# A change to a kernel

A Trainium2 kernel in Tile for eight cores. Each change is traced through the code before it is run; then its result is given, and at the end why.

## The inputs

From the reference program:

~~~python
D_MODEL = 1024
BATCH = 1
SEQ = 256
DEPTH = 1
CHUNK = 64
Q_BLOCK = 128
A_HEADS = 8
A_HEAD_DIM = 64
A_WIDTH = A_HEADS * A_HEAD_DIM
IDX_HEADS = 8
IDX_DIM = 64
IDX_TOPK_MAX = 256
B_HEADS = 4
B_QK_DIM = 64
B_V_DIM = 128
B_QK_WIDTH = B_HEADS * B_QK_DIM
B_WIDTH = B_HEADS * B_V_DIM
MIX_WIDTH = A_WIDTH + B_WIDTH
IN_WIDTH = 3 * A_WIDTH + IDX_HEADS * IDX_DIM + IDX_DIM + IDX_HEADS + 2 * B_QK_WIDTH + 2 * B_WIDTH
REL_BUCKETS = 32
REL_MAX_DIST = 128
N_EXPERTS = 32
TOP_K = 4
D_FF = 1024
SWIGLU_LIMIT = 7.0
SWIGLU_ALPHA = 1.702
ROPE_BASE = 10000.0
RMS_EPS = 1e-5
LN_EPS = 1e-6
kernel_name = "hybrid_dsa_retention_moe_block"
_drawn_inputs = setup_float32
def setup_float32(seed: int = 0) -> dict:
    key = jax.random.key(0)
    ks = jax.random.split(key, 16)
    f32 = jnp.float32
    def nrm(k, shape, scale):
        return jax.random.normal(k, shape, f32) * scale
    return {
        "x": nrm(ks[0], (BATCH, SEQ, D_MODEL), 1.0),
        "norm1_gain": 1.0 + nrm(ks[1], (DEPTH, D_MODEL), 0.02),
        "w_in": nrm(ks[2], (DEPTH, D_MODEL, IN_WIDTH), D_MODEL ** -0.5),
        "rel_bias": nrm(ks[3], (REL_BUCKETS, A_HEADS), 0.5),
        "idx_k_ln_gain": 1.0 + nrm(ks[4], (DEPTH, IDX_DIM), 0.02),
        "idx_k_ln_bias": nrm(ks[5], (DEPTH, IDX_DIM), 0.02),
        "ret_gn_gain": 1.0 + nrm(ks[6], (DEPTH, B_WIDTH), 0.02),
        "w_out": nrm(ks[7], (DEPTH, MIX_WIDTH, D_MODEL), MIX_WIDTH ** -0.5),
        "norm2_gain": 1.0 + nrm(ks[8], (DEPTH, D_MODEL), 0.02),
        "w_router": nrm(ks[9], (DEPTH, D_MODEL, N_EXPERTS), D_MODEL ** -0.5),
        "b_router": nrm(ks[10], (DEPTH, N_EXPERTS), 0.01),
        "w_mlp1": nrm(ks[11], (DEPTH, N_EXPERTS, D_MODEL, 2 * D_FF), D_MODEL ** -0.5),
        "b_mlp1": nrm(ks[12], (DEPTH, N_EXPERTS, 2 * D_FF), 0.01),
        "w_mlp2": nrm(ks[13], (DEPTH, N_EXPERTS, D_FF, D_MODEL), D_FF ** -0.5),
        "b_mlp2": nrm(ks[14], (DEPTH, N_EXPERTS, D_MODEL), 0.01),
        "final_gain": 1.0 + nrm(ks[15], (D_MODEL,), 0.02),
    }
def setup_float32(seed=0):
    import zlib
    import numpy as np
    out = dict(_drawn_inputs(seed))
    spreads = {}
    factors = {'b_mlp1': 8.0, 'b_mlp2': 8.0, 'final_gain': 2.863}
    for name, (base, spread) in spreads.items():
        noise = np.random.default_rng([zlib.crc32(name.encode()), seed]).standard_normal(out[name].shape)
        drawn = base * np.exp(spread * noise) if base else spread * noise
        out[name] = jnp.asarray(drawn.astype(out[name].dtype))
    for name, factor in factors.items():
        out[name] = (out[name] * factor).astype(out[name].dtype)
    return out
def setup_inputs():
    return {k: jnp.asarray(v).astype(jnp.bfloat16) for k, v in setup_float32(0).items()}
~~~

## The kernel

This version passes the check below. Parts that the changes do not touch are left out, as marked.

~~~python
from contextlib import ExitStack
import numpy as np
from concourse import mybir
import concourse.bass as bass
F16 = mybir.dt.float16
F32 = mybir.dt.float32
I32 = mybir.dt.int32
BF = mybir.dt.bfloat16
AF = mybir.ActivationFunctionType
OP = mybir.AluOpType
AX = mybir.AxisListType
CORES = ("core_a", "core_b", "hbm")
WINDOW = 1024
CAP = 64
GROUPS = [list(range(8))]
SYNC = mybir.DependencyInfo(mybir.DependencyClass.Sync, mybir.DependencyReason.DATA)
def input_shard_spec():
    return {
        "rel_bias": (None, CORES),
        "ret_gn_gain": (None, CORES),
        "w_out": (None, None, CORES),
        "w_router": (None, CORES, None),
        "w_mlp1": (None, CORES, None, None),
        "b_mlp1": (None, CORES, None),
        "w_mlp2": (None, CORES, None, None),
        "b_mlp2": (None, CORES, None),
    }
def _bucket(rel):
    n = abs(rel)
    b = 16 if rel > 0 else 0
    if n < 8:
        return b + n
    for i, lim in enumerate((12, 16, 23, 32, 46, 64, 91)):
        if n < lim:
            return b + 8 + i
    return b + 15
def _tables():
    inv = (1.0 / (np.float32(10000.0) ** np.linspace(0.0, 1.0, 32, dtype=np.float32))).astype(np.float32)
    ang = np.arange(256, dtype=np.float32)[:, None] * inv[None, :]
    cos = np.cos(ang).T
    sin = np.sin(ang).T
    rope = np.zeros((64, 256 + 256 + 64), np.float16)
# ... lines 43 to 55 left out
    sel = np.zeros((4, 4, 64), np.float16)
    for e in range(4):
        sel[e, e] = 1.0
    return rope, dec, hot, sel.reshape(4, 256)
def kernel(tc, ins, outs):
    nc = tc.nc
    V, S, G, PE = nc.vector, nc.scalar, nc.gpsimd, nc.tensor
    pid = nc.partition_id()
# ... lines 64 to 66 left out
    NOSYNC = mybir.DependencyInfo(mybir.DependencyClass.NoSync, mybir.DependencyReason.DATA)
    def behind(ins, first):
        tc.add_manual_dep(ins, first.name, NOSYNC, reason="issue order")
        return ins
# ... lines 71 to 75 left out
    w_in = ins["w_in"][0].rearrange("(k p) n -> p k n", p=128)
    x = ins["x"][0]
    def ev(i, out, in_, scale=None):
        if i % 2 == 0:
            if scale is None:
                V.tensor_copy(out, in_)
            else:
                V.tensor_scalar(out, in_, scale, None, OP.mult)
        else:
            if scale is None:
                S.activation(out, in_, AF.Copy)
            else:
                S.activation(out, in_, AF.Copy, scale=scale)
    with (
        tc.tile_pool(name="big", bufs=1) as big,
        tc.tile_pool(name="keep", bufs=1) as keep,
        tc.tile_pool(name="dr", bufs=1, space=bass.MemoryType.DRAM) as dr,
        ExitStack() as early_pools,
    ):
        ch = early_pools.enter_context(tc.tile_pool(name="ch", bufs=1))
        R0, R3 = 0, 32768 * 3 + 32768
        off = [R3]
        def early(shape, dt, name):
            n = int(np.prod(shape[1:])) * mybir.dt.size(dt)
            t = big.tile(shape, dt, name=name, offset=off[0])
            off[0] += (n + 31) // 32 * 32
            assert off[0] <= R3 + 32768, name
            return t
        xt = early([128, 2, 1024], BF, "xt")
        widx = early([128, 8, 64], BF, "widx")
        wkw = early([128, 8, 72], BF, "wkw")
        wqk = early([128, 8, 2, 2, 64], BF, "wqk")
        wv = early([128, 8, 4, 64], BF, "wv")
        hT = early([128, 8, 256], F16, "hT")
        oht = off[0]
        ht = early([128, 2, 1024], F16, "ht")
        off[0] = R3 + 24576
        mixall = early([128, 8, 256], F16, "mixall")
        qiT = early([64, 8, 192], F16, "qiT")
        stream = []
        def load(dst, src, size):
            i = nc.sync.dma_start(out=dst, in_=src)
            stream.append((i, size))
            tot = size
            for j in range(len(stream) - 2, -1, -1):
                tot += stream[j][1]
                if tot > WINDOW:
                    tc.add_manual_dep(i.ins, stream[j][0].ins.name, SYNC, reason="stream window")
                    break
        behind(S.preload_act_table_set("natural_log_exp_and_others").ins, pid_loads[mybir.EngineType.Activation])
        for t in range(2):
            nc.sync.dma_start(out=xt[:, t, :], in_=x.rearrange("(p t) d -> p t d", t=2)[:, t, :])
        prm = ch.tile([10, 128], BF, name="prm")
        S.dma_start(out=prm[0:8, :], in_=ins["norm1_gain"][0].rearrange("(k p) -> k p", p=128))
        S.dma_start(out=prm[8:9, :], in_=bass.AP(ins["idx_k_ln_gain"][:].tensor, 0, [[64, 1], [0, 2], [1, 64]]))
        S.dma_start(out=prm[9:10, :], in_=bass.AP(ins["idx_k_ln_bias"][:].tensor, 0, [[64, 1], [0, 2], [1, 64]]))
        i = S.dma_start(out=widx[:], in_=w_in[:, :, bass.ds(1536 + pid * 64, 64)])
        stream.append((i, 240))
        load(wkw[:], w_in[:, :, 2048:2120], 260)
        wo = ch.tile([128, 8, 128], BF, name="wo")
        load(wo[:], ins["w_out"][0].rearrange("(p b) d -> p b d", b=8), 256)
        behind(stream[-1][0].ins, pid_loads[mybir.EngineType.SP])
        for (m, j, base, st) in ((0, 0, 0, None), (1, 0, 512, None), (0, 1, 2120, 2), (1, 1, 2376, 2)):
            o = base + (pid * 64 if st is None else (pid // 2) * 64)
            load(wqk[:, :, m, j, :], w_in[:, :, bass.ds(o, 64)], 240)
        for j, o in enumerate((1024 + pid * 64, 2632 + pid * 64, 2632 + (pid // 2) * 128 + 64 - (pid % 2) * 64, 3144 + pid * 64)):
            load(wv[:, :, j, :], w_in[:, :, bass.ds(o, 64)], 240)
        cst = keep.tile([128, 448], F16, name="cst")
        ident, flip, tri, iota = (cst[:, 0:128], cst[:, 128:256], cst[:, 256:384], cst[:, 384:448])
        one = keep.tile([128, 128], F16, name="one")
        behind(G.memset(one[:], 1.0).ins, pid_loads[mybir.EngineType.Pool])
        G.affine_select(ident, one[:], [[1, 128]], OP.is_equal, 0.0, base=0, channel_multiplier=-1)
        G.affine_select(flip, one[:], [[1, 128]], OP.is_equal, 0.0, base=-127, channel_multiplier=1)
        G.affine_select(tri, one[:], [[1, 128]], OP.is_ge, 0.0, base=0, channel_multiplier=-1)
        G.iota(iota, [[1, 64]], base=1, channel_multiplier=0, allow_small_or_imprecise_dtypes=True)
        hot = ch.tile([32, 384], F16, name="hot")
        G.dma_start(out=hot[:], in_=hot_d[:, :])
        rb = ch.tile([32, 1], BF, name="rb")
        G.dma_start(out=rb[:], in_=ins["rel_bias"][:, :])
        rope = ch.tile([128, 576], F16, name="rope")
        G.dma_start(out=rope[64:128, :], in_=rope_d[:, :])
        gng = ch.tile([128, 64], BF, name="gng")
        G.dma_start(out=gng[:], in_=ins["ret_gn_gain"][0].partition_broadcast(128))
        dec = ch.tile([128, 256], F16, name="dec")
        G.dma_start(out=dec[:], in_=dec_d[bass.ds(pid // 2, 1)].rearrange("o p n -> p (o n)"))
        xs = ch.tile([128, 2, 128], BF, name="xs")
        G.tensor_copy(xs[:], xt[:, :, bass.ds(pid * 128, 128)])
        wr = ch.tile([128, 32], BF, name="wr")
        G.dma_start(out=wr[:], in_=ins["w_router"][0])
        br = keep.tile([128, 32], BF, name="br")
        G.dma_start(out=br[:], in_=ins["b_router"][0].partition_broadcast(128))
        b1 = keep.tile([4, 2048], BF, name="b1")
        G.dma_start(out=b1[:], in_=ins["b_mlp1"][0])
        prm2 = ch.tile([9, 128], BF, name="prm2")
        G.dma_start(out=prm2[0:8, :], in_=ins["norm2_gain"][0].rearrange("(k p) -> k p", p=128))
        G.dma_start(out=prm2[8:9, :], in_=ins["norm2_gain"][0].rearrange("(k p) -> k p", p=128)[bass.ds(pid, 1), :])
        b2 = keep.tile([4, 1024], BF, name="b2")
        G.dma_start(out=b2[:], in_=ins["b_mlp2"][0])
        sel = keep.tile([4, 256], F16, name="sel")
        G.dma_start(out=sel[:], in_=sel_d[:, :])
        PIECES = ((0, 512), (512, 256), (768, 256))
        selq = keep.tile([4, 128], F16, name="selq")
        G.affine_select(selq[:].rearrange("p (a b) -> p a b", b=4), one[0:4].rearrange("p (a b) -> p a b", b=4), [[0, 32], [1, 4]], OP.is_equal, 0.0, base=0, channel_multiplier=-1)
        fgq = keep.tile([4, 256], BF, name="fgq")
        gf = keep.tile([128, 256], F32, name="gf")
# ... lines 181 to 184 left out
        for e, o in ((0, 0), (1, 32768), (2, 98304)):
            t = big.tile([128, 8, 2048], BF, name=f"w1_{e}", offset=o)
            w1[e] = [t[:, :, 512 * n:512 * n + 512] for n in range(4)]
        for e, o in ((0, 65536), (1, 65536 + 16384), (2, 0), (3, 16384)):
            w2[e] = None
        def wsrc(name, e):
            return ins[name][0, e].rearrange("(k p) f -> p k f", p=128)
        def load_rows(dst, src, width, per):
            for k in range(0, 8, per):
                load(dst[:, k:k + per, :], src[:, k:k + per, :], per * width // 4)
        def load_halves(dst, src):
            for n in range(4):
                load_rows(dst[n], src[:, :, 512 * n:512 * n + 512], 512, 2)
        load_halves(w1[0], wsrc("w_mlp1", 0))
        load_halves(w1[1], wsrc("w_mlp1", 1))
        for e, o in ((0, 65536), (1, 65536 + 16384)):
            w2[e] = big.tile([128, 8, 1024], BF, name=f"w2_{e}", offset=o)
            load_rows(w2[e], wsrc("w_mlp2", e), 1024, 1)
        pin = tc.keep_in_program_order
        pkf = keep.tile([128, 2, 81], F32, name="pk")
        bb = keep.tile([128, 2, 2, 1024], BF, name="bb")
        pkall = keep.tile([128, 8, 162], F32, name="pkall")
        pk = pkf[:].bitcast(F16)
        with (
            tc.tile_pool(name="ps", bufs=8, space=bass.MemoryType.PSUM) as ps,
            tc.collective(replica_groups=GROUPS, shared_outs=[qiT[:], mixall[:], pkall[:]], sems=3) as cc,
        ):
            sem_q, sem_m, sem_p = cc.sems
            def bank(shape, dt, name):
                return ps.tile(shape, dt, name=name, tag="b")
            identb = ch.tile([128, 128], BF, name="identb")
            behind(V.tensor_copy(identb[:], ident).ins, pid_loads[mybir.EngineType.DVE])
            ep = ch.tile([128, 3], F32, name="ep")
            V.memset(ep[:, 2:3], 1.0)
            V.memset(ep[:, 0:1], 1e-5)
            V.memset(ep[:, 1:2], 1e-6)
            prmf = ch.tile([128, 10], F32, name="prmf")
            gn1f, lngf = prmf[:, 0:8], prmf[:, 8:10]
            prmf2 = keep.tile([128, 9], F32, name="prmf2")
            gn2f, gn2of = prmf2[:, 0:8], prmf2[:, 8:9]
            def warm(n, pool, after=None, **kw):
                if after is not None:
                    with tc.issue_after(after.ins):
                        warm(n, pool, **kw)
                    return
                pw = pool.tile([128, 512], F32, name="pw", **kw)
                for i in range(n):
                    PE.matmul(pw[:, 0:448], ident, cst[:], start=True, stop=True)
            warm(9, ps, tag="b")
            ss = ch.tile([128, 2], F32, name="ss")
            rs = ch.tile([128, 2], F32, name="rs")
# ... lines 236 to 253 left out
            qim = ch.tile([64, 192], F16, name="qim")
            kin = ch.tile([128, 2, 64], F16, name="kin")
            kiT = ch.tile([64, 256], F16, name="kiT")
            wi = ch.tile([128, 2, 8], F16, name="wi")
            kst = ch.tile([128, 2, 6], F32, name="kst")
            kmv = ch.tile([128, 2, 2], F32, name="kmv")
            krs = ch.tile([128, 2], F32, name="krs")
# ... lines 261 to 264 left out
            inc = cc.remote_dma_broadcast_einops(qiT[:], qim[:], remote_sem=sem_q, repeat="R p f -> S p R f")
            cc.wait_inc(sem_q, inc, acquire=[qiT[:]])
            pki = bank([128, 2, 72], F32, "pki")
            for t in range(2):
# ... lines 269 to 276 left out
            for t in range(2):
                V.tensor_scalar(kin[:, t, :], pki[:, t, 0:64], kmv[:, t, 0:1], krs[:, t:t + 1], OP.subtract, OP.mult)
            dwA = ch.tile([128, 8, 128], F16, name="dwA")
            dwB = big.tile([128, 8, 64], F16, name="dwB", offset=R3 + 2048)
            G.tensor_tensor(dwB[64:128], cst[64:128, 64:128].unsqueeze(1).to_broadcast([64, 8, 64]), wi[64:128, 0, :].unsqueeze(2).to_broadcast([64, 8, 64]), OP.mult)
            G.tensor_tensor(dwA[:], ident.unsqueeze(1).to_broadcast([128, 8, 128]), wi[:, 1, :].unsqueeze(2).to_broadcast([128, 8, 128]), OP.mult)
            qkT = ch.tile([128, 2, 256], F16, name="qkT")
            for m in range(2):
                pq = bank([128, 256], F32, "pqk")
                for k in range(8):
                    pin(PE.matmul(pq[:], wqk[:, k, m].rearrange("p a b -> p (a b)"), hT[:, k, :], start=k == 0, stop=k == 7))
                behind(S.activation(qkT[:, m, :], pq[:], AF.Copy, scale=0.125 if m == 0 else 1.0).ins, kex.ins)
            vt = ch.tile([128, 2, 192], F16, name="vt")
            gg = ch.tile([128, 2, 64], F32, name="gg")
            sg = ch.tile([128, 2, 64], F32, name="sg")
            pv = bank([128, 2, 256], F32, "pv")
            def values(t):
                for k in range(8):
                    pin(PE.matmul(pv[:, t, :], hT[:, k, 128 * t:128 * t + 128], wv[:, k].rearrange("p a b -> p (a b)"), start=k == 0, stop=k == 7))
            tk = bank([64, 256], F16, "tk")
            for t in range(2):
                pin(PE.transpose(tk[:, 128 * t:128 * t + 128], kin[:, t, :], ident))
            values(0)
            pu = bank([1, 384], F32, "pu")
            rbh = ch.tile([32, 1], F16, name="rbh")
            with tc.issue_after(nrm.ins):
                V.tensor_copy(rbh[:], rb[:])
            pin(PE.matmul(pu[:], rbh[:], hot[:], start=True, stop=True))
            us = ch.tile([1, 384], F16, name="us")
            V.tensor_copy(us[:], pu[:])
            ud = dr.tile([1, 384], F16, name="ud")
            G.dma_start(out=ud[:], in_=us[:])
            tf = ch.tile([128, 256], F16, name="tf")
            uda = ud[:]
            G.dma_start(out=tf[:], in_=bass.AP(uda.tensor, uda.offset, [[1, 128], [1, 256]]))
            S.activation(kiT[:], tk[:], AF.Identity, scale=lngf[0:64, 0:1], bias=lngf[0:64, 1:2])
            t1 = ch.tile([128, 512], F16, name="t1")
            G.tensor_tensor(t1[64:128, :].rearrange("p (a b) -> p a b", a=2), qkT[64:128], rope[64:128, 0:256].unsqueeze(1).to_broadcast([64, 2, 256]), OP.mult)
            rA = big.tile([128, 8, 256], F16, name="rA", offset=oht)
            rB = big.tile([128, 8, 128], F16, name="rB", offset=R3)
            for g2 in range(2):
                pd = bank([128, 4, 128], F32, "pdb")
                for j in range(4):
                    PE.matmul(pd[64:128, j, :], qiT[:, 4 * g2 + j, 0:64], kiT[:, 0:128], start=True, stop=True)
                if g2:
                    V.tensor_scalar(rB[64:128, 4 * g2:4 * g2 + 4, :], pd[64:128], 0.0, None, OP.max)
                else:
                    S.activation(rB[64:128, 4 * g2:4 * g2 + 4, :], pd[64:128], AF.Relu)
            for g2 in range(4):
                pd = bank([128, 2, 256], F32, "pd")
                for j in range(2):
                    PE.matmul(pd[:, j, :], qiT[:, 2 * g2 + j, 64:192], kiT[:], start=True, stop=True)
                dst = rA[:, 2 * g2:2 * g2 + 2, :]
                if g2 == 1:
                    V.tensor_scalar(dst, pd[:], 0.0, None, OP.max)
                else:
                    S.activation(dst, pd[:], AF.Relu)
            prt = bank([128, 512], F32, "prt")
            PE.matmul(prt[64:128, :], rope[64:128, 512:576], qkT[64:128].rearrange("p a b -> p (a b)"), start=True, stop=True)
            sB = bank([128, 128], F32, "sB")
            sA = bank([128, 256], F32, "sA")
            for h in range(8):
                PE.matmul(sB[64:128, :], dwB[64:128, h, :], rB[64:128, h, :], start=h == 0, stop=h == 7)
            for h in range(8):
                PE.matmul(sA[:], dwA[:, h, :], rA[:, h, :], start=h == 0, stop=h == 7)
            WA = ch.tile([128, 256], F32, name="WA")
            WB = ch.tile([128, 128], F32, name="WB")
            G.memset(WB[0:64, 0:64], -3e38)
            G.memset(WB[0:64, 64:128], -1e30)
            G.memset(WA[0:64, 192:256], -1e30)
            S.activation(WB[64:128, :], sB[64:128, :], AF.Copy)
            S.activation(WA[:, 0:192], sA[:, 0:192], AF.Copy)
            S.activation(WA[64:128, 192:256], sA[64:128, 192:256], AF.Copy)
            rq = ch.tile([128, 2, 256], F16, name="rq")
            t2 = big.tile([128, 512], F16, name="t2", offset=R3 + 3072)
            V.tensor_tensor(t2[64:128, :].rearrange("p (a b) -> p a b", a=2), prt[64:128, :].rearrange("p (a b) -> p a b", a=2), rope[64:128, 256:512].unsqueeze(1).to_broadcast([64, 2, 256]), OP.mult)
            V.tensor_tensor(rq[64:128].rearrange("p a b -> p (a b)"), t1[64:128, :], t2[64:128, :], OP.add)
            values(1)
            S.activation(vt[:], pv[:, :, 0:192], AF.Copy)
            S.activation(gg[:], pv[:, :, 192:256], AF.Copy)
            G.tensor_scalar(sg[:], gg[:], -80.0, None, OP.max)
            S.activation(sg[:], sg[:], AF.Exp, scale=-1.0)
            S.activation(sg[:], sg[:], AF.Ln, bias=ep[:, 2:3])
            S.activation(sg[:], sg[:], AF.Exp, scale=-1.0)
            G.tensor_tensor(gg[:], gg[:], sg[:], OP.mult)
            for t in range(2):
                G.tensor_tensor(gg[:, t, :], gg[:, t, :], gng[:], OP.mult)
            m8 = ch.tile([128, 16, 8], F32, name="m8")
            lg = ch.tile([128, 384], F32, name="lg")
            ex = ch.tile([128, 384], F16, name="ex")
            mx = ch.tile([128, 2], F32, name="mx")
            sm = ch.tile([128, 2], F32, name="sm")
            pl = bank([128, 384], F32, "pl")
            def probs(t, W, a, b):
                V.tensor_scalar(lg[:, a:b], W[:], -1e35, 1e30, OP.is_lt, OP.mult)
                V.scalar_tensor_tensor(lg[:, a:b], lg[:, a:b], -1e30, pl[:, a:b], OP.add, OP.add)
                V.tensor_reduce(mx[:, t:t + 1], lg[:, a:b], AX.X, OP.max, negate=True)
                S.activation(ex[:, a:b], lg[:, a:b], AF.Exp, bias=mx[:, t:t + 1], accum_out=sm[:, t:t + 1])
# ... lines 375 to 380 left out
            sT = ch.tile([128, 384], F16, name="sT")
            V.tensor_tensor(sT[:, 0:256], pst[:, 0:256], dec[:], OP.mult)
            V.tensor_tensor(sT[:, 256:384], pst[:, 256:384], dec[:, 0:128], OP.mult)
            py = bank([128, 2, 128], F32, "py")
            PE.matmul(py[:, 0, :], sT[:, 0:128], vt[:, 0, 64:192], start=True, stop=True)
            PE.matmul(py[:, 1, :], sT[:, 128:256], vt[:, 0, 64:192], start=True, stop=False)
            PE.matmul(py[:, 1, :], sT[:, 256:384], vt[:, 1, 64:192], start=False, stop=True)
            for it in range(4):
                V.max(m8[:, it, :], WA[:])
                V.match_replace(WA[:], m8[:, it, :], WA[:], -3e38)
            yst = ch.tile([128, 2, 6], F32, name="yst")
            ymv = ch.tile([128, 2, 2], F32, name="ymv")
            yrs = ch.tile([128, 2], F32, name="yrs")
            yn = ch.tile([128, 2, 64], F32, name="yn")
# ... lines 395 to 398 left out
            S.activation(yrs[:], yrs[:], AF.Exp, scale=-0.5)
            PE.matmul(pl[:, 0:128], qkT[0:64, 0, 0:128], qkT[0:64, 1, 0:128], start=True, stop=False)
            PE.matmul(pl[:, 0:128], flip, tf[:, 128:256], start=False, stop=True)
            PE.matmul(pl[:, 128:384], qkT[0:64, 0, 128:256], qkT[0:64, 1, :], start=True, stop=False)
            PE.matmul(pl[:, 128:384], flip, tf[:], start=False, stop=True)
            mt = ch.tile([128, 2, 128], F16, name="mt")
            for t in range(2):
                V.tensor_scalar(yn[:, t, :], py[:, t, 0:64], ymv[:, t, 0:1], yrs[:, t:t + 1], OP.subtract, OP.mult)
                G.tensor_tensor(mt[:, t, 64:128], yn[:, t, :], gg[:, t, :], OP.mult)
            probs(0, WB, 0, 128)
            pe_ = bank([128, 3, 128], F16, "peT")
            eT = ch.tile([128, 3, 128], F16, name="eT")
            po = bank([128, 2, 64], F32, "po")
            PE.transpose(pe_[:, 0, :], ex[:, 0:128], ident)
            S.activation(eT[:, 0, :], pe_[:, 0, :], AF.Copy)
            PE.matmul(po[:, 0, :], eT[:, 0, :], vt[:, 0, 0:64], start=True, stop=True)
            pprm2 = bank([128, 10], BF, "pprm2")
            PE.transpose(pprm2[:, 0:9], prm2[:], identb[0:9, 0:9])
            S.activation(prmf2[:], pprm2[:, 0:9], AF.Copy)
            wrg = ch.tile([128, 32], F16, name="wrg")
            G.tensor_scalar(wrg[:], wr[:], gn2of, None, OP.mult)
            for it in range(4, 8):
                V.max(m8[:, it, :], WA[:])
                V.match_replace(WA[:], m8[:, it, :], WA[:], -3e38)
            warm(6, ps, tag="b")
            probs(1, WA, 128, 384)
            V.reciprocal(sm[:], sm[:])
            for j in range(1, 3):
                PE.transpose(pe_[:, j, :], ex[:, 128 * j:128 * j + 128], ident)
            V.tensor_copy(eT[:, 1:3, :], pe_[:, 1:3, :])
            PE.matmul(po[:, 1, :], eT[:, 1, :], vt[:, 0, 0:64], start=True, stop=False)
            PE.matmul(po[:, 1, :], eT[:, 2, :], vt[:, 1, 0:64], start=False, stop=True)
            for t in range(2):
                V.tensor_scalar(mt[:, t, 0:64], po[:, t, :], sm[:, t:t + 1], None, OP.mult)
            pm = bank([128, 256], F16, "pm")
            for t in range(2):
                mm = PE.transpose(pm[:, 128 * t:128 * t + 128], mt[:, t, :], ident)
            mine = ch.tile([128, 256], F16, name="mine")
            V.tensor_copy(mine[:], pm[:])
            inc = 0
            for h in range(2):
                inc += cc.remote_dma_broadcast_einops(mixall[64 * h:64 * h + 64], mine[64 * h:64 * h + 64], remote_sem=sem_m, repeat="R (a b) f -> S (R a) b f", sizes={"b": 8})
            cc.wait_inc(sem_m, inc, acquire=[mixall[:]])
            with tc.issue_after(mm.ins):
                for i in range(8):
                    pb = bank([128, 512], F32, "pb")
                    PE.matmul(pb[:], sel[:, 128 * (i // 4):128 * (i // 4) + 128], b1[:, 512 * (i % 4):512 * (i % 4) + 512], start=True, stop=True)
                    ev(i, bb[:, i // 4, :, 256 * (i % 4):256 * (i % 4) + 256], pb[:].rearrange("p (f two) -> p two f", two=2))
                warm(4, ps, tag="b")
            px = bank([128, 2, 128], F32, "px")
            pxT = bank([128, 256], F32, "pxT")
            for t in range(2):
                for r in range(8):
                    PE.matmul(pxT[:, 128 * t:128 * t + 128], wo[:, r, :], mixall[:, r, t::2], start=r == 0, stop=False)
                PE.matmul(pxT[:, 128 * t:128 * t + 128], xs[:, t, :], identb[:], start=False, stop=True)
            for t in range(2):
                for r in range(8):
                    PE.matmul(px[:, t, :], mixall[:, r, t::2], wo[:, r, :], start=r == 0, stop=r == 7)
            x1T = ch.tile([128, 256], F16, name="x1T")
# ... lines 458 to 462 left out
            sq = ch.tile([128, 128], F32, name="sq")
# ... lines 464 to 466 left out
            inc = cc.remote_dma_broadcast_einops(pkall[:], pkf[:].rearrange("p t c -> p (t c)"), remote_sem=sem_p, repeat="R p f -> S p R f")
            cc.wait_inc(sem_p, inc, acquire=[pkall[:]])
            warm(26, ps, tag="b")
        early_pools.close()
        w1[3] = []
        for n in range(4):
            w1[3].append(big.tile([128, 8, 512], BF, name=f"w1_3_{n}", offset=R3 + 8192 * n)[:])
            for e in (2, 3):
                load_rows(w1[e][n], wsrc("w_mlp1", e)[:, :, 512 * n:512 * n + 512], 512, 2)
        with (
            tc.tile_pool(name="mo", bufs=1) as mo,
            tc.tile_pool(name="pz", bufs=1, space=bass.MemoryType.PSUM) as pz,
        ):
            po = [[pz.tile([128, 512], F32, name=f"po{t}{hf}", tag=f"po{t}{hf}") for hf in range(2)] for t in range(2)]
            id8 = mo.tile([128, 128], F16, name="id8")
# ... lines 482 to 487 left out
            red = mo.tile([128, 2, 33], F32, name="red")
            V.tensor_reduce(red[:, :, 0:32], pv4[:, :, :, 128:160].rearrange("p r t c -> p t c r"), AX.X, OP.add)
            V.tensor_reduce(red[:, :, 32], pvf[:, :, 80, :], AX.X, OP.add)
            ep2 = mo.tile([128, 1], F32, name="ep2")
            V.memset(ep2[:], 1e-5)
            rs2 = mo.tile([128, 2], F32, name="rs2")
            S.activation(rs2[:], red[:, :, 32], AF.Ln, scale=1.0 / 1024, bias=ep2[:])
            S.activation(rs2[:], rs2[:], AF.Exp, scale=-0.5)
            lo = mo.tile([128, 2, 32], F32, name="lo")
            for t in range(2):
                V.scalar_tensor_tensor(lo[:, t, :], red[:, t, 0:32], rs2[:, t:t + 1], br[:], OP.mult, OP.add)
            t8 = mo.tile([128, 2, 8], F32, name="t8")
            for t in range(2):
                V.max(t8[:, t, :], lo[:, t, :])
            msk = mo.tile([128, 2, 32], F32, name="msk")
            V.tensor_tensor(msk[:], lo[:], t8[:, :, 3:4].to_broadcast([128, 2, 32]), OP.is_ge)
            mown = mo.tile([128, 2, 4], F16, name="mown")
            V.tensor_copy(mown[:], msk[:, :, bass.ds(pid * 4, 4)])
            ppos = pz.tile([128, 2, 4], F32, name="ppos", tag="t")
# ... lines 507 to 510 left out
            pos = mo.tile([128, 2, 4], F32, name="pos")
            V.tensor_tensor(pos[:], ppos[:], mown[:], OP.mult)
            cnt = mo.tile([128, 1], F32, name="cnt")
            V.tensor_reduce(cnt[:], ppos[:, 1, :], AX.X, OP.max)
            cnti = mo.tile([128, 1], I32, name="cnti")
            V.tensor_copy(cnti[:], cnt[:])
            P = mo.tile([128, 2, 4, 64], F16, name="P")
# ... lines 518 to 520 left out
            ET = mybir.EngineType
            QS = [ET.PE, ET.DVE, ET.Activation, ET.Pool, ET.SP]
# ... lines 523 to 525 left out
            hg = mo.tile([128, 8, 256], F16, name="hg")
            for r2 in range(4):
                ph = pz.tile([128, 2, 256], F32, name="ph", tag=("z", "z", "y", "t")[r2], bufs=2 if r2 < 2 else 1)
# ... lines 529 to 537 left out
            ex4 = mo.tile([128, 2, 32], F32, name="ex4")
            nm = mo.tile([128, 2], F32, name="nm")
            V.tensor_scalar(nm[:], t8[:, :, 0], -1.0, None, OP.mult)
            gs = mo.tile([128, 2], F32, name="gs")
# ... lines 542 to 547 left out
            cmb = mo.tile([128, 2, 4], F32, name="cmb")
            for t in range(2):
                V.tensor_scalar(cmb[:, t, :], ex4[:, t, bass.ds(pid * 4, 4)], gs[:, t:t + 1], None, OP.mult)
            cmh = mo.tile([128, 2, 4], F16, name="cmh")
            V.tensor_copy(cmh[:], cmb[:])
            Pg = mo.tile([128, 2, 4, 64], F16, name="Pg")
# ... lines 554 to 556 left out
            pgT = mo.tile([128, 2, 2, 128], F16, name="pgT")
            pg = pz.tile([128, 2, 2, 128], F16, name="pg", tag="t")
# ... lines 559 to 562 left out
            cT = mo.tile([4, 2, 128], F16, name="cT")
            pc = pz.tile([4, 2, 128], F16, name="pc", tag="y")
# ... lines 565 to 568 left out
            def swiglu(z, dst, tmp=None, bias=None):
                zz = z[:].rearrange("p (f two) -> p f two", two=2)
                gl, ln, sg2 = tmp or [mo.tile([128, 256], F16, name=q, tag=q, bufs=2) for q in ("gl", "ln", "sg2")]
# ... lines 572 to 581 left out
            pgf = pz.tile([128, 256], F32, name="pgf", tag="t")
            PE.matmul(pgf[:], selq[:], fgq[:], start=True, stop=True)
            V.tensor_copy(gf[:], pgf[:])
            pa = pz.tile([128, 2, 2, 128], F16, name="pa", tag="t")
            def up(pr, between=None, before_turn=None):
                es = (2 * pr, 2 * pr + 1)
                act = mo.tile([128, 1024], F16, name="act", tag="act", bufs=2)
                aT = mo.tile([128, 8, 128], F16, name="aT", tag="aT", bufs=2)
                def turn(n):
                    for j in range(2):
                        PE.transpose(pa[:, n % 2, j, :], act[:, 256 * n + 128 * j:256 * n + 128 * j + 128], ident)
                    ev(n, aT[:, 2 * n:2 * n + 2, :], pa[:, n % 2])
                for n in range(4):
                    z = pz.tile([128, 512], F32, name="z", tag="z", bufs=2)
# ... lines 596 to 616 left out
            for e, o in ((2, 0), (3, 16384)):
                w2[e] = big.tile([128, 8, 1024], BF, name=f"w2_{e}", offset=o)
            for n, (c0, w) in enumerate(PIECES):
                for e in (2, 3):
                    ends = ((2, 4, 6, 8), (4, 8), (4, 8) if e == 2 else (4, 6, 8))[n]
                    k0 = 0
                    for k1 in ends:
                        load(w2[e][:, k0:k1, c0:c0 + w], wsrc("w_mlp2", e)[:, k0:k1, c0:c0 + w], (k1 - k0) * w // 4)
                        k0 = k1
            def down(y, aT, pr, c0, w, js=range(8), pin=lambda i: i):
                for j in js:
                    for i in range(2):
                        pin(PE.matmul(y[64 * i:64 * i + 64, 0:w], aT[:, j, 64 * i:64 * i + 64], w2[2 * pr + i][:, j, c0:c0 + w], start=j == 0, stop=j == 7))
            yb0 = mo.tile([128, 1024], F16, name="yb0")
            def first(hf):
                y = pz.tile([128, 512], F32, name="y", tag="y")
                down(y, aT0, 0, 512 * hf, 512)
                ev(hf, yb0[:, 512 * hf:512 * hf + 512], y[:])
            def head(aT):
                y0.append(pz.tile([128, 512], F32, name="y", tag="y"))
                down(y0[0], aT, 1, 0, 512, range(6), pin)
            y0 = []
            def between(n):
                if n == 0:
                    first(1)
                elif n == 1:
                    for t in range(2):
                        for hf in range(2):
                            o = po[t][hf][:]
                            PE.matmul(o, cT[:, t, :], b2[:, 512 * hf:512 * hf + 512], start=False, stop=True, skip_group_check=True)
                            PE.matmul(o, pgT[:, 0, t, :], yb0[:, 512 * hf:512 * hf + 512], start=False, stop=True, skip_group_check=True)
# ... lines 648 to 650 left out
            with fits.Else():
                o = 32768 + 8704
                st = big.tile([128, 8, 512], BF, name="st", offset=o)
                hTa = big.tile([128, 8, 256], F16, name="hTa", offset=o + 8192)
                acf = big.tile([128, 2, 1024], F16, name="acf", offset=o + 12288)
                aTf = big.tile([128, 8, 256], F16, name="aTf", offset=o + 16384)
                zs = big.tile([128, 512], F32, name="zs", offset=o + 20480)
                zf = [pz.tile([128, 512], F32, name="zf", tag="z", bufs=2) for _ in range(2)]
                tmp = [big.tile([128, 256], F16, name=f"tmp{i}", offset=o + 22528 + 512 * i) for i in range(3)]
                dg = mo.tile([128, 2, 128], F16, name="dg")
                for t in range(2):
                    V.tensor_scalar(dg[:, t, :], ident, rs2[:, t:t + 1], None, OP.mult)
                ov = mo.tile([128, 2, 4], F32, name="ov")
# ... lines 664 to 670 left out
                ove = mo.tile([128, 2], F32, name="ove")
                selx = mo.tile([4, 128], F16, name="selx")
# ... lines 673 to 698 left out
            tc.add_manual_dep(pre.ins, last[0].ins.name, mybir.DependencyInfo(mybir.DependencyClass.NoSync, mybir.DependencyReason.DATA), reason="table after the last sigmoid")
            yp, recv, fall = [], [], []
            off2 = 32768
            def late(shape, dt, name):
                nonlocal off2
                t = big.tile(shape, dt, name=name, offset=off2)
                off2 += (int(np.prod(shape[1:])) * mybir.dt.size(dt) + 31) // 32 * 32
                return t
# ... lines 707 to 716 left out
            fo = [mo.tile([128, 128], F16, name="fo0"), mo.tile([128, 64], F16, name="fo1"), mo.tile([128, 35], F32, name="fo2")]
            fj = mo.tile([128, 128], F16, name="fj")
            held = mo.tile([1, 1], BF, name="held")
            sh = {"q": 4, "t": 2}
            with tc.collective(replica_groups=GROUPS, shared_outs=[r[:] for r in recv] + [f[:] for f in fall], sems=6) as cc:
                sems = cc.sems
                incs = {}
                def out_of(n):
                    c0, w = PIECES[n]
                    if n == 1:
                        S.activation(yb[:, c0:c0 + w], ys[n][:, 0:w], AF.Copy)
                    else:
                        V.tensor_copy(yb[:, c0:c0 + w], ys[n][:, 0:w])
                def scatter(n):
                    c0, w = PIECES[n]
                    for t in range(2):
                        o = po[t][c0 // 512][:, c0 % 512:c0 % 512 + w]
                        pin(PE.matmul(o, pgT[:, 1, t, :], yb[:, c0:c0 + w], start=False, stop=True, skip_group_check=True))
                        ev(t, yp[n][:, t, :], o)
                def send(n):
                    incs[n] = cc.remote_dma_broadcast_einops(recv[n][:], yp[n][:], remote_sem=sems[n], rearrange="R (S a) t (q c) -> S (a t q) R c", sizes={"q": 4})
                def reduce(n):
                    c0, w = PIECES[n]
                    sl = slice(c0 // 4, (c0 + w) // 4)
                    cc.wait_inc(sems[n], incs[n], acquire=[recv[n][:]])
                    pf = pz.tile([128, w // 4], F32, name=f"pf{n}", tag="tyz"[n], bufs=2 if n == 2 else 1)
                    for r in range(8):
                        PE.matmul(pf[:], ident, recv[n][:, r, :], start=r == 0, stop=r == 7)
                    fc = fcs[n]
                    V.tensor_copy(fc[:], pf[:])
                    V.scalar_tensor_tensor(fj[:, 0:w // 4], fc[:], 1.0, fc[:], OP.mult, OP.mult, accum_out=fo[2][:, 32 + n:33 + n])
                    V.tensor_tensor(fo[n][:] if n < 2 else fo[2][:].bitcast(F16)[:, 0:64], fc[:], gf[:, sl], OP.mult)
                def share(n):
                    if n < 2:
                        incs[3 + n] = cc.remote_dma_broadcast_einops(fall[n][:], fo[n][:], remote_sem=sems[3 + n], repeat="R (a t q) c -> S (R a) t (q c)", sizes=sh)
                    else:
                        incs[5] = cc.remote_dma_broadcast_einops(fall[2][:], fo[2][:], remote_sem=sems[5], repeat="R (a t q) c -> S (R a) t q c", sizes=sh)
                hold = G.tensor_copy(held[:], w2[3][0:1, 3, 1023:1024])
                ys = y0 + [pz.tile([128, 512], F32, name="y", tag="z", bufs=2) for _ in range(2)]
# ... lines 756 to 775 left out
                for n in range(3):
                    cc.wait_inc(sems[3 + n], incs[3 + n], acquire=[fall[n][:]])
                fs = mo.tile([128, 2], F32, name="fs")
                fr = mo.tile([128, 2], F32, name="fr")
# ... lines 780 to 793 left out
~~~

## The check

Each version is built for the chip and then run in the instruction-level simulator with its race detector on. The run must end, and the outputs must be finite and agree with the reference within bounds. A version can fail by a data race, a semaphore race, a deadlock, NaN or inf, wrong values, a read of memory that it has not written, or a refusal by the build. The simulator fills memory that was never written with NaN and refuses most reads of bytes that still belong to an earlier tile. Tile gives a tile its slot at its first write; tiles of one tag take their slots in the order in which the code first writes them, while other ready work may be reordered; a deadlock over slots is found when the kernel is built. The race detector takes semaphore waits and drains, with what follows from them, as order. Queue order serves between TensorE's matmuls and transposes, except in the row-tile case below; on another engine it does not order a compute instruction's write after an earlier compute instruction's read, whatever the distance. It also counts as data races, when nothing orders them, two engines on one PSUM bank and 32-partition quadrant, reads included; two matmuls from different row tiles of one tiling mode into one bank and quadrant; and two Pool instructions in which different Q7 cores both read or both write the same 16 partitions, the cores being counted from each operand's start partition. A wait on an engine's compute instruction covers its earlier compute instructions. Most reads of SBUF or PSUM bytes last written under another tensor's name are refused, padding included.

## Change 1, to the kernel above

~~~diff
--- before.py
+++ after.py
@@ -104,12 +104,12 @@
         xt = early([128, 2, 1024], BF, "xt")
         widx = early([128, 8, 64], BF, "widx")
         wkw = early([128, 8, 72], BF, "wkw")
-        wqk = early([128, 8, 2, 2, 64], BF, "wqk")
-        wv = early([128, 8, 4, 64], BF, "wv")
+        wpr = early([128, 8, 384], BF, "wpr")
         hT = early([128, 8, 256], F16, "hT")
         oht = off[0]
         ht = early([128, 2, 1024], F16, "ht")
-        off[0] = R3 + 24576
+        off[0] = R3 + 22528
+        recvp = early([128, 8, 128], F16, "recvp")
         mixall = early([128, 8, 256], F16, "mixall")
         qiT = early([64, 8, 192], F16, "qiT")
         stream = []
@@ -119,7 +119,7 @@
             tot = size
             for j in range(len(stream) - 2, -1, -1):
                 tot += stream[j][1]
-                if tot > WINDOW:
+                if tot > WINDOW + (256 if len(stream) < 12 else 0):
                     tc.add_manual_dep(i.ins, stream[j][0].ins.name, SYNC, reason="stream window")
                     break
         behind(S.preload_act_table_set("natural_log_exp_and_others").ins, pid_loads[mybir.EngineType.Activation])
@@ -135,11 +135,14 @@
         wo = ch.tile([128, 8, 128], BF, name="wo")
         load(wo[:], ins["w_out"][0].rearrange("(p b) d -> p b d", b=8), 256)
         behind(stream[-1][0].ins, pid_loads[mybir.EngineType.SP])
-        for (m, j, base, st) in ((0, 0, 0, None), (1, 0, 512, None), (0, 1, 2120, 2), (1, 1, 2376, 2)):
-            o = base + (pid * 64 if st is None else (pid // 2) * 64)
-            load(wqk[:, :, m, j, :], w_in[:, :, bass.ds(o, 64)], 240)
-        for j, o in enumerate((1024 + pid * 64, 2632 + pid * 64, 2632 + (pid // 2) * 128 + 64 - (pid % 2) * 64, 3144 + pid * 64)):
-            load(wv[:, :, j, :], w_in[:, :, bass.ds(o, 64)], 240)
+        kind, odd, high = pid // 2, pid % 2, pid // 4
+        last = (kind + 1) // 4
+        o = kind * 512 + odd * 256 + last * 1608
+        for k in range(0, 8, 4):
+            load(wpr[:, k:k + 4, 0:256], w_in[:, k:k + 4, bass.ds(o, 256)], 256)
+        for j in range(2):
+            o = 2120 + 256 * kind - 192 * last + (128 + 64 * j) - 128 * odd + 64 * j * high + 128 * (high * (1 - odd))
+            load(wpr[:, :, 256 + 64 * j:320 + 64 * j], w_in[:, :, bass.ds(o, 64)], 240)
         cst = keep.tile([128, 448], F16, name="cst")
         ident, flip, tri, iota = (cst[:, 0:128], cst[:, 128:256], cst[:, 256:384], cst[:, 384:448])
         one = keep.tile([128, 128], F16, name="one")
@@ -207,9 +210,9 @@
         pk = pkf[:].bitcast(F16)
         with (
             tc.tile_pool(name="ps", bufs=8, space=bass.MemoryType.PSUM) as ps,
-            tc.collective(replica_groups=GROUPS, shared_outs=[qiT[:], mixall[:], pkall[:]], sems=3) as cc,
+            tc.collective(replica_groups=GROUPS, shared_outs=[recvp[:], qiT[:], mixall[:], pkall[:]], sems=4) as cc,
         ):
-            sem_q, sem_m, sem_p = cc.sems
+            sem_q, sem_m, sem_p, sem_a = cc.sems
             def bank(shape, dt, name):
                 return ps.tile(shape, dt, name=name, tag="b")
             identb = ch.tile([128, 128], BF, name="identb")
@@ -280,23 +283,29 @@
             dwB = big.tile([128, 8, 64], F16, name="dwB", offset=R3 + 2048)
             G.tensor_tensor(dwB[64:128], cst[64:128, 64:128].unsqueeze(1).to_broadcast([64, 8, 64]), wi[64:128, 0, :].unsqueeze(2).to_broadcast([64, 8, 64]), OP.mult)
             G.tensor_tensor(dwA[:], ident.unsqueeze(1).to_broadcast([128, 8, 128]), wi[:, 1, :].unsqueeze(2).to_broadcast([128, 8, 128]), OP.mult)
-            qkT = ch.tile([128, 2, 256], F16, name="qkT")
-            for m in range(2):
-                pq = bank([128, 256], F32, "pqk")
-                for k in range(8):
-                    pin(PE.matmul(pq[:], wqk[:, k, m].rearrange("p a b -> p (a b)"), hT[:, k, :], start=k == 0, stop=k == 7))
-                behind(S.activation(qkT[:, m, :], pq[:], AF.Copy, scale=0.125 if m == 0 else 1.0).ins, kex.ins)
-            vt = ch.tile([128, 2, 192], F16, name="vt")
-            gg = ch.tile([128, 2, 64], F32, name="gg")
-            sg = ch.tile([128, 2, 64], F32, name="sg")
-            pv = bank([128, 2, 256], F32, "pv")
-            def values(t):
-                for k in range(8):
-                    pin(PE.matmul(pv[:, t, :], hT[:, k, 128 * t:128 * t + 128], wv[:, k].rearrange("p a b -> p (a b)"), start=k == 0, stop=k == 7))
+            prj = [bank([128, 384], F32, "prj") for _ in range(2)]
+            sp = big.tile([128, 8, 2, 64], F16, name="sp", offset=R3 + 4096)
+            def project(t, ks):
+                for k in ks:
+                    pin(PE.matmul(prj[t][:], hT[:, k, 128 * t:128 * t + 128], wpr[:, k, :], start=k == 0, stop=k == 7))
+            project(0, range(8))
+            project(1, range(2))
             tk = bank([64, 256], F16, "tk")
             for t in range(2):
                 pin(PE.transpose(tk[:, 128 * t:128 * t + 128], kin[:, t, :], ident))
-            values(0)
+            project(1, range(2, 8))
+            for t in range(2):
+                mine4 = sp[:, bass.ds(odd * 4, 4), t, :]
+                other4 = sp[:, bass.ds(4 - odd * 4, 4), t, :].rearrange("p (j d) c -> p j d c", d=2)
+                own = prj[t][:, 0:256].rearrange("p (i c) -> p i c", c=64)
+                two = prj[t][:, 256:384].rearrange("p (j c) -> p j c", c=64).unsqueeze(2).to_broadcast([128, 2, 2, 64])
+                if t == 0:
+                    behind(S.activation(mine4, own, AF.Copy).ins, kex.ins)
+                    S.activation(other4, two, AF.Copy)
+                else:
+                    V.tensor_copy(mine4, own)
+                    V.tensor_copy(other4, two)
+            inc_a = cc.remote_dma_broadcast_einops(recvp[:], sp[:].rearrange("p s t c -> p s (t c)"), remote_sem=sem_a, rearrange="R p S f -> S p R f")
             pu = bank([1, 384], F32, "pu")
             rbh = ch.tile([32, 1], F16, name="rbh")
             with tc.issue_after(nrm.ins):
@@ -310,8 +319,6 @@
             uda = ud[:]
             G.dma_start(out=tf[:], in_=bass.AP(uda.tensor, uda.offset, [[1, 128], [1, 256]]))
             S.activation(kiT[:], tk[:], AF.Identity, scale=lngf[0:64, 0:1], bias=lngf[0:64, 1:2])
-            t1 = ch.tile([128, 512], F16, name="t1")
-            G.tensor_tensor(t1[64:128, :].rearrange("p (a b) -> p a b", a=2), qkT[64:128], rope[64:128, 0:256].unsqueeze(1).to_broadcast([64, 2, 256]), OP.mult)
             rA = big.tile([128, 8, 256], F16, name="rA", offset=oht)
             rB = big.tile([128, 8, 128], F16, name="rB", offset=R3)
             for g2 in range(2):
@@ -331,8 +338,6 @@
                     V.tensor_scalar(dst, pd[:], 0.0, None, OP.max)
                 else:
                     S.activation(dst, pd[:], AF.Relu)
-            prt = bank([128, 512], F32, "prt")
-            PE.matmul(prt[64:128, :], rope[64:128, 512:576], qkT[64:128].rearrange("p a b -> p (a b)"), start=True, stop=True)
             sB = bank([128, 128], F32, "sB")
             sA = bank([128, 256], F32, "sA")
             for h in range(8):
@@ -347,18 +352,33 @@
             S.activation(WB[64:128, :], sB[64:128, :], AF.Copy)
             S.activation(WA[:, 0:192], sA[:, 0:192], AF.Copy)
             S.activation(WA[64:128, 192:256], sA[64:128, 192:256], AF.Copy)
+            cc.wait_inc(sem_a, inc_a, acquire=[recvp[:]])
+            stat = big.tile([128, 4, 2, 2, 64], F16, name="stat", offset=R3 + 6272)
+            rv = recvp[:].rearrange("p (k h) f -> p k h f", h=2)
+            for two, at in ((0, high), (1, 1 - high)):
+                G.tensor_copy(stat[:, :, two:two + 1].rearrange("p k o t c -> p k o (t c)"), rv[:, :, bass.ds(at, 1), :])
+            qkT = ch.tile([128, 2, 256], F16, name="qkT")
+            for m in range(2):
+                pq = bank([128, 256], F16, "pqk")
+                for t in range(2):
+                    PE.transpose(pq[:, 128 * t:128 * t + 128], stat[:, m, :, t, :], ident)
+                S.activation(qkT[:, m, :], pq[:], AF.Copy, scale=0.125 if m == 0 else 1.0)
+            t1 = ch.tile([128, 512], F16, name="t1")
+            G.tensor_tensor(t1[64:128, :].rearrange("p (a b) -> p a b", a=2), qkT[64:128], rope[64:128, 0:256].unsqueeze(1).to_broadcast([64, 2, 256]), OP.mult)
+            prt = bank([128, 512], F32, "prt")
+            PE.matmul(prt[64:128, :], rope[64:128, 512:576], qkT[64:128].rearrange("p a b -> p (a b)"), start=True, stop=True)
             rq = ch.tile([128, 2, 256], F16, name="rq")
             t2 = big.tile([128, 512], F16, name="t2", offset=R3 + 3072)
             V.tensor_tensor(t2[64:128, :].rearrange("p (a b) -> p a b", a=2), prt[64:128, :].rearrange("p (a b) -> p a b", a=2), rope[64:128, 256:512].unsqueeze(1).to_broadcast([64, 2, 256]), OP.mult)
             V.tensor_tensor(rq[64:128].rearrange("p a b -> p (a b)"), t1[64:128, :], t2[64:128, :], OP.add)
-            values(1)
-            S.activation(vt[:], pv[:, :, 0:192], AF.Copy)
-            S.activation(gg[:], pv[:, :, 192:256], AF.Copy)
-            G.tensor_scalar(sg[:], gg[:], -80.0, None, OP.max)
+            gg = ch.tile([128, 2, 64], F32, name="gg")
+            sg = ch.tile([128, 2, 64], F32, name="sg")
+            gate = stat[:, 3, 0]
+            G.tensor_scalar(sg[:], gate, -80.0, None, OP.max)
             S.activation(sg[:], sg[:], AF.Exp, scale=-1.0)
             S.activation(sg[:], sg[:], AF.Ln, bias=ep[:, 2:3])
-            S.activation(sg[:], sg[:], AF.Exp, scale=-1.0)
-            G.tensor_tensor(gg[:], gg[:], sg[:], OP.mult)
+            sgl = S.activation(sg[:], sg[:], AF.Exp, scale=-1.0)
+            G.tensor_tensor(gg[:], gate, sg[:], OP.mult)
             for t in range(2):
                 G.tensor_tensor(gg[:, t, :], gg[:, t, :], gng[:], OP.mult)
             m8 = ch.tile([128, 16, 8], F32, name="m8")
@@ -382,9 +402,9 @@
             V.tensor_tensor(sT[:, 0:256], pst[:, 0:256], dec[:], OP.mult)
             V.tensor_tensor(sT[:, 256:384], pst[:, 256:384], dec[:, 0:128], OP.mult)
             py = bank([128, 2, 128], F32, "py")
-            PE.matmul(py[:, 0, :], sT[:, 0:128], vt[:, 0, 64:192], start=True, stop=True)
-            PE.matmul(py[:, 1, :], sT[:, 128:256], vt[:, 0, 64:192], start=True, stop=False)
-            PE.matmul(py[:, 1, :], sT[:, 256:384], vt[:, 1, 64:192], start=False, stop=True)
+            PE.matmul(py[:, 0, :], sT[:, 0:128], stat[:, 2:4, 1, 0, :], start=True, stop=True)
+            PE.matmul(py[:, 1, :], sT[:, 128:256], stat[:, 2:4, 1, 0, :], start=True, stop=False)
+            PE.matmul(py[:, 1, :], sT[:, 256:384], stat[:, 2:4, 1, 1, :], start=False, stop=True)
             for it in range(4):
                 V.max(m8[:, it, :], WA[:])
                 V.match_replace(WA[:], m8[:, it, :], WA[:], -3e38)
@@ -403,15 +423,19 @@
             PE.matmul(pl[:, 128:384], flip, tf[:], start=False, stop=True)
             mt = ch.tile([128, 2, 128], F16, name="mt")
             for t in range(2):
-                V.tensor_scalar(yn[:, t, :], py[:, t, 0:64], ymv[:, t, 0:1], yrs[:, t:t + 1], OP.subtract, OP.mult)
+                V.tensor_scalar(yn[:, t, :], py[:, t, bass.ds(odd * 64, 64)], ymv[:, t, 0:1], yrs[:, t:t + 1], OP.subtract, OP.mult)
                 G.tensor_tensor(mt[:, t, 64:128], yn[:, t, :], gg[:, t, :], OP.mult)
+            for i in range(8):
+                pb = bank([128, 512], F32, "pb")
+                pin(PE.matmul(pb[:], sel[:, 128 * (i // 4):128 * (i // 4) + 128], b1[:, 512 * (i % 4):512 * (i % 4) + 512], start=True, stop=True))
+                behind(S.activation(bb[:, i // 4, :, 256 * (i % 4):256 * (i % 4) + 256], pb[:].rearrange("p (f two) -> p two f", two=2), AF.Copy).ins, sgl.ins)
             probs(0, WB, 0, 128)
             pe_ = bank([128, 3, 128], F16, "peT")
             eT = ch.tile([128, 3, 128], F16, name="eT")
             po = bank([128, 2, 64], F32, "po")
             PE.transpose(pe_[:, 0, :], ex[:, 0:128], ident)
             S.activation(eT[:, 0, :], pe_[:, 0, :], AF.Copy)
-            PE.matmul(po[:, 0, :], eT[:, 0, :], vt[:, 0, 0:64], start=True, stop=True)
+            PE.matmul(po[:, 0, :], eT[:, 0, :], stat[:, 2, 0, 0, :], start=True, stop=True)
             pprm2 = bank([128, 10], BF, "pprm2")
             PE.transpose(pprm2[:, 0:9], prm2[:], identb[0:9, 0:9])
             S.activation(prmf2[:], pprm2[:, 0:9], AF.Copy)
@@ -426,8 +450,8 @@
             for j in range(1, 3):
                 PE.transpose(pe_[:, j, :], ex[:, 128 * j:128 * j + 128], ident)
             V.tensor_copy(eT[:, 1:3, :], pe_[:, 1:3, :])
-            PE.matmul(po[:, 1, :], eT[:, 1, :], vt[:, 0, 0:64], start=True, stop=False)
-            PE.matmul(po[:, 1, :], eT[:, 2, :], vt[:, 1, 0:64], start=False, stop=True)
+            PE.matmul(po[:, 1, :], eT[:, 1, :], stat[:, 2, 0, 0, :], start=True, stop=False)
+            PE.matmul(po[:, 1, :], eT[:, 2, :], stat[:, 2, 0, 1, :], start=False, stop=True)
             for t in range(2):
                 V.tensor_scalar(mt[:, t, 0:64], po[:, t, :], sm[:, t:t + 1], None, OP.mult)
             pm = bank([128, 256], F16, "pm")
@@ -439,12 +463,7 @@
             for h in range(2):
                 inc += cc.remote_dma_broadcast_einops(mixall[64 * h:64 * h + 64], mine[64 * h:64 * h + 64], remote_sem=sem_m, repeat="R (a b) f -> S (R a) b f", sizes={"b": 8})
             cc.wait_inc(sem_m, inc, acquire=[mixall[:]])
-            with tc.issue_after(mm.ins):
-                for i in range(8):
-                    pb = bank([128, 512], F32, "pb")
-                    PE.matmul(pb[:], sel[:, 128 * (i // 4):128 * (i // 4) + 128], b1[:, 512 * (i % 4):512 * (i % 4) + 512], start=True, stop=True)
-                    ev(i, bb[:, i // 4, :, 256 * (i % 4):256 * (i % 4) + 256], pb[:].rearrange("p (f two) -> p two f", two=2))
-                warm(4, ps, tag="b")
+            warm(9, ps, tag="b")
             px = bank([128, 2, 128], F32, "px")
             pxT = bank([128, 256], F32, "pxT")
             for t in range(2):
~~~

### Trace

1. Hunks in order.
- `wqk`/`wv` become `wpr` [128,8,384]. `off[0]` moves to R3+22528 and `recvp` [128,8,128] is added.
- The load window is 256 wider for the first entries.
- Each core loads 256 + 2×64 columns by `kind`, `odd`, `high`, `last`.
- The collective has four semaphores and shares `recvp`.
- Two `prj` banks, `sp` at R3+4096, and an exchange on `sem_a` replace the direct q/k/v projections.
- `t1` and `prt` move below the wait. `stat` at R3+6272 is filled by Pool, and `qkT` comes from PE transposes.
- `gg`, `py`, `po` read `stat`. `yn` reads `py` at `odd*64`.
- The bias loop moves up, pinned, all on ACT. `warm(9)` replaces it.

2. Bytes from R3. `xt` 0–4096, `widx` to 5120, `wkw` to 6272, `wpr` (8·384·2 = 6144) to 12416, `hT` to 16512, `ht` to 20608. `recvp` takes 22528–24576, `mixall` to 28672, `qiT` to 31744, under the 32768 assert. Do peers write `recvp` over something live? `ht` now ends at 20608, so no printed early tile shares its bytes.

3. Overlays. `sp` 4096–6144 lies on `widx` and `wkw`. Their readers are the index projections, which come before the writes to `sp` in the code. `stat` 6272–8320 lies on `wpr`, whose last reader is `project(1, range(2, 8))`. That reader feeds `sp` and hence the exchange before `stat` is written. `rB` 0–2048, `dwB` to 3072 and `t2` to 4096 stop where `sp` begins. `rA` at `oht` = 16512 covers just `ht`. Tile tracks overlap of accesses, and each write follows its reader in the code.

4. Does the column map give the right weights? Block: kind 0 gives 0/256 (A q), kind 1 gives 512/768 (k), kind 2 gives 1024/1280 (v), kind 3 gives 1536+1608 = 3144/3400 (gate), ending at 3656 = IN_WIDTH. Pieces: pid 0 gives 2120+128+64j, which is B q heads 2, 3. Pid 1 gives heads 0, 1. Pid 3 (kind 1) gives 2376+64j. Pid 4 (kind 2, high 1, odd 0): 2120+512+128+64j+64j+128 = 2632+256+128j, the first halves of v heads 2, 3. Pid 7 (kind 3, odd 1): 2120+768−192+128+64j−128+64j = 2696+128j, the second halves of heads 0, 1. All are as intended. Term-by-term maxima also stay inside the width: 3272+64 for the pieces.

5. Is every slot of `sp` written with the right head? `mine4` is slots odd·4..+3, block i to slot odd·4+i, which is that receiver's head. `other4` is the other four slots, and slot base+2j+d gets piece j. Odd 0: slots 4, 5 get head 2 and slots 6, 7 head 3. Odd 1: slots 0, 1 get head 0 and slots 2, 3 head 1. This matches head pid//2. ACT fills t=0, VectorE t=1, so all 2048 bytes are written before the send reads them.

6. The exchange: `"R p S f -> S p R f"`, with sp local [p,S,f] and recvp local [p,R,f]. Source R puts its slot S in receiver S's row R. `rv` splits R into (kind, odd). Receiver pid 5 (high 1): its A head 5 was sent by odd = 1 cores, and `(0, high)` picks h=1. Its B head 2 was sent by odd = 0 cores to slots 4, 5, and `(1, 1 - high)` picks h=0. Receiver 0: h=0 for A, h=1 for B, also right. Shapes agree: [128,4,1,128] on both sides. Pool touches SBUF only here.

7. Semaphores. Is `sem_a` met by other increments? `cc.sems` unpacks four names for `sems=4`, and only the `sp` send uses `sem_a`. The wait uses `inc_a`, which no later `inc = 0` disturbs. The send needs only local projections, so no core's send waits for its own receipt. `acquire=[recvp[:]]` precedes the copies.

8. Meaning of `stat` [kind, two, t, c]. `stat[:, m, :, t, :]` transposed gives partitions 0–63 A and 64–127 B, token columns 128t+p, as the old `qkT`. The output is F16 from F16, as a transpose writes its input dtype. The 0.125 scale stays on m=0. `stat[:, 2:4, 1, t, :]` is v first half, then second half. The old `vt` had the own half first. The core's own half is now at `odd*64`, which `yn` reads. Mean and variance over 128 columns do not depend on the order; the lines computing `ymv` are left out. A's v is `stat[:, 2, 0]`, the gate `stat[:, 3, 0]`.

9. Operand forms. Matmul's moving operand [128,2,64] and the transpose input [128,2,64] have two free dims against a flat 128-column output. The Trainium skill's SBUF page says later dims are element steps along the partition, which fits: step 256 elements by kind, 128 by two. Whether the builder compares ranks is not shown, so this is the residual risk. Register offsets are element aligned. `4 - odd * 4` and `high * (1 - odd)` are register expressions; the product of two is new, and nothing printed refuses it.

10. PSUM. `prj` is 1536 bytes, one bank per t. ACT reads `prj[0]` and VectorE `prj[1]`, in different banks. The accumulation in `prj[1]` is interrupted by `tk` transposes in another bank, so the bits that the transpose clears are not `prj[1]`'s (the Trainium skill's PSUM page: the clear covers only the output's bank).

11. Do the eight `pb` banks deadlock the eight slots of tag "b"? First-write order is py, pl, pb×8, pe_, po. During the loop `pl` and, until `yn`, `py` stay live, leaving about six slots. Each `pb` is freed by an ACT copy placed after `sgl`. `sgl` depends on Pool's `sg`, which depends on `stat`, none on `pb`. So slots turn over. The same tile `bb` is fully written: halves i//4, columns 256·(i%4).

12. Pool neighbours. The `stat` copies, `sg` and `gg` all start at partition 0, so the same Q7 core holds the same partitions. `t1` starts at 64 and reads `qkT` (ACT-written) and `rope`.

13. Names. `last` is now a register value; later `last[0]` needs its own binding in left-out lines, which the earlier version also needed. `vt`, `wqk`, `wv`, `pv` have no printed reader left. `t1`, `prt` follow the new `qkT`.

14. Later reuse: `w1_3` tiles overwrite `sp`, `stat`, `recvp`. Their readers (send, PE and Pool, the two copies) are traced accesses before those loads.

15. Weighing: no printed line breaks order, addressing or values. The riskiest new access is Pool's read of `recvp` after the all-to-all, closed by `cc.wait_inc(sem_a, inc_a, acquire=[recvp[:]])`. What remains is a refusal over the three-dimensional PE operands or the register product, which no line shows. The forecast is a pass.

Verdict before the run: it passes the check (chance of passing: 70 in 100).

### Result

The version was refused by the build.

~~~text
AssertionError: matmul: the stationary operand (lhsT) lowers to [[1024, 128], [128, 2], [1, 64]], which must be a [K, M] pattern with exactly one free dimension (got 3 dims including the partition dim); slice or rearrange lhsT so its free dims merge (the compiler back end: "RHS AP can only have one free dimension")
~~~

## Trying a fix

The build refuses the stationary operand of `PE.transpose(pq[:, 128 * t:128 * t + 128], stat[:, m, :, t, :], ident)`, a line of the change. `stat` is [128, 4, 2, 2, 64], read as kind, two, t, c: a row is 1024 elements, two steps 128, t steps 64. Fixing t leaves the lowered [128, 2], [1, 64], whose blocks have the other t between them, so they cannot merge. Step 9 saw these dims but weighed a rank check, not the stationary operand's single free dimension. A repair must put both two blocks of one token tile side by side. Reordering `stat` as kind, t, two, c does that with the same bytes and copies; each reader must follow. The `py` operands are moving ones and may keep a step of 256, but their outputs are given matching dims.

~~~diff
--- before.py
+++ after.py
@@ -357,10 +357,10 @@
             rv = recvp[:].rearrange("p (k h) f -> p k h f", h=2)
             for two, at in ((0, high), (1, 1 - high)):
-                G.tensor_copy(stat[:, :, two:two + 1].rearrange("p k o t c -> p k o (t c)"), rv[:, :, bass.ds(at, 1), :])
+                G.tensor_copy(stat[:, :, :, two, :], rv[:, :, bass.ds(at, 1), :].rearrange("p k o (t c) -> p k (o t) c", t=2))
             qkT = ch.tile([128, 2, 256], F16, name="qkT")
             for m in range(2):
                 pq = bank([128, 256], F16, "pqk")
                 for t in range(2):
-                    PE.transpose(pq[:, 128 * t:128 * t + 128], stat[:, m, :, t, :], ident)
+                    PE.transpose(pq[:, 128 * t:128 * t + 128], stat[:, m, t].rearrange("p a b -> p (a b)"), ident)
                 S.activation(qkT[:, m, :], pq[:], AF.Copy, scale=0.125 if m == 0 else 1.0)
             t1 = ch.tile([128, 512], F16, name="t1")
@@ -374,5 +374,5 @@
             gg = ch.tile([128, 2, 64], F32, name="gg")
             sg = ch.tile([128, 2, 64], F32, name="sg")
-            gate = stat[:, 3, 0]
+            gate = stat[:, 3, :, 0, :]
             G.tensor_scalar(sg[:], gate, -80.0, None, OP.max)
             S.activation(sg[:], sg[:], AF.Exp, scale=-1.0)
@@ -403,7 +403,8 @@
             V.tensor_tensor(sT[:, 256:384], pst[:, 256:384], dec[:, 0:128], OP.mult)
             py = bank([128, 2, 128], F32, "py")
-            PE.matmul(py[:, 0, :], sT[:, 0:128], stat[:, 2:4, 1, 0, :], start=True, stop=True)
-            PE.matmul(py[:, 1, :], sT[:, 128:256], stat[:, 2:4, 1, 0, :], start=True, stop=False)
-            PE.matmul(py[:, 1, :], sT[:, 256:384], stat[:, 2:4, 1, 1, :], start=False, stop=True)
+            py4 = py[:].rearrange("p t (a c) -> p t a c", c=64)
+            PE.matmul(py4[:, 0], sT[:, 0:128], stat[:, 2:4, 0, 1, :], start=True, stop=True)
+            PE.matmul(py4[:, 1], sT[:, 128:256], stat[:, 2:4, 0, 1, :], start=True, stop=False)
+            PE.matmul(py4[:, 1], sT[:, 256:384], stat[:, 2:4, 1, 1, :], start=False, stop=True)
             for it in range(4):
                 V.max(m8[:, it, :], WA[:])
@@ -452,5 +453,5 @@
             V.tensor_copy(eT[:, 1:3, :], pe_[:, 1:3, :])
             PE.matmul(po[:, 1, :], eT[:, 1, :], stat[:, 2, 0, 0, :], start=True, stop=False)
-            PE.matmul(po[:, 1, :], eT[:, 2, :], stat[:, 2, 0, 1, :], start=False, stop=True)
+            PE.matmul(po[:, 1, :], eT[:, 2, :], stat[:, 2, 1, 0, :], start=False, stop=True)
             for t in range(2):
                 V.tensor_scalar(mt[:, t, 0:64], po[:, t, :], sm[:, t:t + 1], None, OP.mult)
~~~

`stat[:, m, t]` now covers 128 consecutive elements, so the stationary operand has one free dimension. Both Pool copies have shape [128, 4, 2, 64] on each side, start at partition 0 and together still write all 2048 bytes. The gate and both value reads pick the same elements as before. Remaining risks are faults hidden behind the refusal: the register offset into `py`, the bank turnover of the eight `pb` tiles, and orders in left-out lines. A pass is more likely than not. Chance of passing: 66 in 100.

The patched version passed the check.

The run confirms the reordered `stat` with all its readers; the patched version was not run on a chip. The patch cures the fault for the check and gives up no part of the change. The need for the `py4` outputs is unproven. "A repair must put both two blocks of one token tile side by side" is too strong: by the message's rule, two 64-column transposes per token tile would also do, untried.

## Why change 1 failed

The rule that decides the case, exactly one free dimension for the stationary operand, comes from the message. It reaches a transpose because the Trainium skill's TensorE page gives one as `out = in.T @ identity`, which makes the data the stationary side. The moving side is not held to it: the patched version passes with `stat[:, 2:4, 0, 1, :]` there. Before the change the stationary slice `wqk[:, k, m]` was contiguous and flattened, so its dims merged.

On a chip. The build refuses this version, so no program exists and nothing reaches a chip.

The trace in hindsight. Step 9 went wrong. It recorded the steps of a multi-step pattern, "step 256 elements by kind, 128 by two", and let the operands through, with only a residual risk that the builder compares ranks, because the SBUF page's rule on later dims allows them. It also put "Matmul's moving operand [128,2,64] and the transpose input" together, although the two are on different sides of the array. Step 8 took the transposes as sound on values and dtype alone.

The printed code gave a hint: the stationary slice `wqk[:, k, m].rearrange("p a b -> p (a b)")` is flattened, and `mixall[:, r, t::2]`, stationary in the `px` matmuls, has one strided free dim. Trying the same flattening on `stat[:, m, :, t, :]` would have shown that it does not merge.

Step 15 called the Pool read of `recvp` the riskiest new access and took it as closed. It did name a refusal over the three-dimensional PE operands as part of what remained, yet it still forecast a pass. The register product that step 9 also doubted, `high * (1 - odd)`, is unchanged in the patched version, which passed.

To carry over. When a change feeds a slice of a multi-dimensional tile to a transpose or as lhsT, write out its steps and check that the free dims merge into one; the moving operand of these matmuls was not held to that.
